# A change to a kernel

A Trainium2 kernel in raw Bass. Each change is traced through the code before it is run; then its result is given, and at the end why.

## The inputs

From the reference program:

~~~python
D_MODEL = 2048
BATCH = 1
SEQ = 256
DEPTH = 1
MIX_WIDTH = D_MODEL
RWKV_WIDTH = MIX_WIDTH // 2
CONV_WIDTH = MIX_WIDTH - RWKV_WIDTH
HEAD_DIM = 64
RWKV_HEADS = RWKV_WIDTH // HEAD_DIM
CONV_GROUPS = CONV_WIDTH // HEAD_DIM
CONV_K = 3
DECAY_LORA = max(32, int(round(1.8 * RWKV_WIDTH ** 0.5 / 32)) * 32)
AAA_LORA = max(32, int(round(1.8 * RWKV_WIDTH ** 0.5 / 32)) * 32)
GATE_LORA = max(32, int(round(0.6 * RWKV_WIDTH ** 0.8 / 32)) * 32)
RWKV_COLS = 3 * RWKV_WIDTH + DECAY_LORA + AAA_LORA + GATE_LORA
CONV_COLS = 3 * CONV_WIDTH
IN_COLS = RWKV_COLS + CONV_COLS
NORM_EPS = 1e-6
GN_EPS = 64e-5
PEER_HEADS = 8
N_KEYS = 128
N_EXPERTS = N_KEYS * N_KEYS
PEER_QUERY_DIM = 256
PEER_HALF = PEER_QUERY_DIM // 2
PEER_TOPK = 16
PEER_TOKEN_BLOCK = 128
kernel_name = 'hybrid_rwkv7_shortconv_peer_layer'
_drawn_inputs = setup_inputs
def setup_inputs(seed: int = 0) -> dict:
    key = jax.random.key(seed)
    ks = jax.random.split(key, 32)
    L, D = DEPTH, D_MODEL
    nrm = lambda k, shape, std: jax.random.normal(k, shape, jnp.float32) * std
    return {
        'x': nrm(ks[0], (BATCH, SEQ, D), 1.0),
        'c': nrm(ks[1], (BATCH, D), 1.0),
        'ada_w': nrm(ks[2], (L, D, 6 * D), 0.5 * D ** -0.5),
        'ada_b': nrm(ks[3], (L, 6 * D), 0.01),
        'pre_mix_w': 1.0 + nrm(ks[4], (L, D), 0.02),
        'post_mix_w': 1.0 + nrm(ks[5], (L, D), 0.02),
        'w_in': nrm(ks[6], (L, D, IN_COLS), D ** -0.5),
        'rwkv_mix': jax.random.uniform(ks[7], (L, RWKV_COLS), jnp.float32),
        'w0': -1.0 + nrm(ks[8], (L, RWKV_WIDTH), 0.5),
        'w_up': nrm(ks[9], (L, DECAY_LORA, RWKV_WIDTH), 0.1),
        'a0': nrm(ks[10], (L, RWKV_WIDTH), 0.1),
        'a_up': nrm(ks[11], (L, AAA_LORA, RWKV_WIDTH), 0.5 * AAA_LORA ** -0.5),
        'g_up': nrm(ks[12], (L, GATE_LORA, RWKV_WIDTH), GATE_LORA ** -0.5),
        'k_k': 0.85 + nrm(ks[13], (L, RWKV_WIDTH), 0.05),
        'k_a': 1.0 + nrm(ks[14], (L, RWKV_WIDTH), 0.05),
        'r_k': nrm(ks[15], (L, RWKV_HEADS, HEAD_DIM), 0.1),
        'ln_x_w': 1.0 + nrm(ks[16], (L, RWKV_WIDTH), 0.02),
        'ln_x_b': nrm(ks[17], (L, RWKV_WIDTH), 0.01),
        'conv_w': nrm(ks[18], (L, CONV_K, CONV_WIDTH), CONV_K ** -0.5),
        'conv_norm_w': 1.0 + nrm(ks[19], (L, CONV_WIDTH), 0.02),
        'w_out': nrm(ks[20], (L, MIX_WIDTH, D), MIX_WIDTH ** -0.5),
        'pre_ffn_w': 1.0 + nrm(ks[21], (L, D), 0.02),
        'post_ffn_w': 1.0 + nrm(ks[22], (L, D), 0.02),
        'w_q': nrm(ks[23], (L, D, PEER_HEADS * PEER_QUERY_DIM), D ** -0.5),
        'sub_keys_1': nrm(ks[24], (L, PEER_HEADS, N_KEYS, PEER_HALF), PEER_HALF ** -0.5),
        'sub_keys_2': nrm(ks[25], (L, PEER_HEADS, N_KEYS, PEER_HALF), PEER_HALF ** -0.5),
        'expert_u': nrm(ks[26], (L, N_EXPERTS, D), D ** -0.5),
        'expert_v': nrm(ks[27], (L, N_EXPERTS, D), (PEER_HEADS * PEER_TOPK) ** -0.5),
    }
def setup_inputs(seed=0):
    import zlib
    import numpy as np
    out = dict(_drawn_inputs(seed))
    spreads = {}
    factors = {'k_k': 2.943, 'ln_x_w': 3.373, 'ln_x_b': 5.758, 'post_ffn_w': 8.0}
    for name, (base, spread) in spreads.items():
        noise = np.random.default_rng([zlib.crc32(name.encode()), seed]).standard_normal(out[name].shape)
        drawn = base * np.exp(spread * noise) if base else spread * noise
        out[name] = __import__('jax').numpy.asarray(drawn.astype(out[name].dtype))
    for name, factor in factors.items():
        out[name] = (out[name] * factor).astype(out[name].dtype)
    return out
~~~

## The kernel

This version passes the check below. Parts that the changes do not touch are left out, as marked.

~~~python
from contextlib import ExitStack
import math
import numpy as np
import concourse.bass as bass
from concourse import mybir
ALU = mybir.AluOpType
ACT = mybir.ActivationFunctionType
AX = mybir.AxisListType
F32 = mybir.dt.float32
I32 = mybir.dt.int32
U32 = mybir.dt.uint32
BF16 = mybir.dt.bfloat16
P = 128
D = 2048
T = 256
TB = T // P
KC = D // P
VECS = 6
VEC_ORDER = (1, 0, 2, 3, 4, 5)
SL = 2048
RING = 8
GROUP = 512
KT = 4
TILES = KC // KT
ZS = T + 1
R, K, V, B, C, X_ = range(6)
WSLOTS = 6
LORA = 3
PAIRS = 8
PC = 16
MIX_R, MIX_K, MIX_V, W0, A0, K_K, K_A, R_K, LN_W, LN_B, CW0, CW1, CW2, CN = range(14)
CH = 64
NCH = T // CH
LEVELS = 6
DECAY = math.exp(-0.5)
HEADS, TOPK, NKEYS = 8, 16, 128
KTOP = HEADS * TOPK
ADA_SLOTS = 6
EG = 4
EW = D // EG
EK = KC // EG
EPOS = 8
A_BASE = 6
C_PMW, C_PFW, C_PG1, C_PG2, C_AB, C_C, C_ML, C_PP = 0, 16, 32, 48, 64, 160, 176, 180
NCOL = C_PP + PAIRS * PC
ACT_K = [k for k in range(KC) if k // 2 % 2 == 0]
VEC_K = [k for k in range(KC) if k // 2 % 2 == 1]
ACT_H = " ".join(f"h{k}" for k in ACT_K)
VEC_H = " ".join(f"h{k}" for k in VEC_K)
OUT_K = tuple(k for k in range(KC) if k % PAIRS != PAIRS - 1) + (PAIRS - 1, KC - 1)
OUT_BANKS = ((6, 7), (0, 1), (2, 3), (0, 1))
class Steps:
    def __init__(self, sem, names, lead=False):
        self.sem, self.names, self.per = sem, names.split(), len(names.split())
        assert len(set(self.names)) == self.per
        self.lead = self.per if lead else 0
        self.next = 0
    def at(self, name, i=0):
        return i * self.per + (self.lead + self.names.index(name) + 1)
    def done(self, ins, name):
        assert self.names[self.next % self.per] == name, (self.names[self.next % self.per], name)
        self.next += 1
        return ins.then_inc(self.sem, 1)
def build_layer(nc, x, cols, ada, w_in, w_tail, lora_up, keys,
                u_dense, u_rows, v_dense, v_rows, out):
    with ExitStack() as ctx:
        arena_size = 53200
        arena = ctx.enter_context(nc.sbuf_tensor("arena", [P, arena_size], F32))
        ps = ctx.enter_context(nc.psum_tensor("ps", [P, 4096], F32))
        top = [0]
        def take(n):
            a = top[0]
            top[0] += n
            assert top[0] <= arena_size, top[0]
            return a
        def view(a, *shape):
            n = int(np.prod(shape))
            v = arena[:, a:a + n]
            if len(shape) == 2:
                v = v.rearrange("p (a b) -> p a b", a=shape[0])
            if len(shape) == 3:
                v = v.rearrange("p (a b c) -> p a b c", a=shape[0], b=shape[1])
            return v
        def new(*shape):
            return view(take(int(np.prod(shape))), *shape)
        def sem(name):
            return ctx.enter_context(nc.semaphore(name))
        def bank(b, lo=0, hi=512):
            return ps[:, b * 512 + lo:b * 512 + hi]
        def pairs(b):
            return ps[:, b * 512:(b + 2) * 512].rearrange("p (a b) -> p a b", a=2)[:, :, 0:2 * (P + CH)].rearrange("p a (b c) -> p a b c", b=2)
        def bank3(b, n):
            return bank(b).rearrange("p (a b) -> p a b", a=n)
# ... lines 94 to 142 left out
        LT = new(NCH, P)
        LTm = [new(NCH, P) for _ in range(2)]
        X, XT, T1 = new(NCH, P), new(NCH, P), new(NCH, P)
        AKT = new(NCH, P)
        RBK = new(NCH, 2, CH)
        vtok, btok, ktok = new(NCH, P), new(NCH, P), new(NCH, P)
        UA = new(NCH, 2, P)
# ... lines 150 to 179 left out
        gsum, grec = new(HEADS), new(HEADS)
        idx = new(TB, KTOP)
        idx2T = new(T)
        ident_h = new(P // 2).bitcast(BF16)
        idx1_h = [new(KTOP // 2).bitcast(BF16) for _ in range(TB)]
        actv, wv = new(TB, KTOP), new(TB, KTOP)
        assert take(0) <= ring_at + 3 * SL
        row_at = take(0)
# ... lines 188 to 193 left out
        early_tile_u = [view(a, KU, P) for a in early_at]
        gate, idx1f, idx2f = (view(front_at + n * TB * KTOP, TB, KTOP) for n in range(3))
        val1T, wT = (view(front_at + (3 + n) * TB * KTOP, T) for n in range(2))
        q_slot = [ring[:, 7, :], view(yT_at, D), view(yT_at + D, D), gw1]
        total = [view(b * GV, GV) for b in range(TB)]
# ... lines 199 to 278 left out
        NADA = (VECS - 2) * KC
        def early_tile(q):
            n = q % ADA_SLOTS
            return (ring[:, WSLOTS + n, :], land[WSLOTS + n]) if n < 2 else (early[:, n - 2, :], early_land[n - 2])
        def early_free(eng, q):
            g, pos = divmod(q, EPOS)
            if pos == 0:
                eng.wait_ge(p0.sem, p0.at(f"w{g}"))
            eng.wait_ge(v0.sem, v0.at(f"d{g}_{pos}_1_1"))
        def sums(b):
            return ps[:, b * 5 * GROUP:b * 5 * GROUP + VD]
        def product_slot(j):
            n, m = len(u_tile), len(early_tile_u)
            if n <= j < n + m:
                return early_tile_u[j - n], early_u_land[j - n], 1
            i = j if j < n else j - m
            return u_tile[i % n], tile_land[i % n], i // n + 1
        def tile_of(a, n):
            return a[n] if isinstance(n, int) else a[bass.ds(n, 1)].rearrange("a p n -> p (a n)")
        @block.sync
        def _(sp):
# ... lines 300 to 317 left out
            def round_loads(i, last):
# ... lines 319 to 321 left out
                for t in range(8):
# ... lines 323 to 326 left out
                    if last and t < 6:
                        sp.wait_ge(w_used, LORA + 6 * PAIRS - WSLOTS + t + 1)
                        s = (LORA + t) % WSLOTS
                        sp.dma_start(ring[:, s, :], w_tail[t]).then_inc(land[s], 16)
                    if t < 6 or not last:
                        sp.wait_ge(ada_used, i * 8 + (2 + t - 1))
                        s = WSLOTS + t % 2
# ... lines 334 to 347 left out
            def query_tile(q):
                sp.dma_start(q_slot[q % len(q_slot)], w_tail[22 + q]).then_inc(q_land[q % len(q_slot)], 16)
            def product_tile(j):
                dst, landed, _ = product_slot(j)
                sp.dma_start(dst.rearrange("p a b -> p (a b)"), u_dense[j]).then_inc(landed, 16)
# ... lines 353 to 371 left out
                    product_tile(q + 2)
            for j in range(11, 4 + len(early_tile_u)):
                product_tile(j)
            for j in range(4 + len(early_tile_u), NKEYS):
                sp.wait_ge(tile_ps, j - 3 if j >= 8 + len(early_tile_u) else j - 3 - len(early_tile_u))
                product_tile(j)
            for j in range(NKEYS, 2 * NKEYS):
                sp.wait_ge(tile_ps, max(j - 3, NKEYS))
                if j == NKEYS + 3:
                    sp.wait_ge(u_dot, last_use(UROWS - 1))
                sp.dma_start(v_tile[j % len(v_tile)], v_dense[j - NKEYS]).then_inc(v_tile_land[j % len(v_tile)], 16)
                if j - 4 == NKEYS + (TB + 1) * D // P:
                    sp.wait_ge(stored, 16)
                    sp.dma_start(xf[:, :, :], rows_of(out)).then_inc(x_in, 16)
            for tb in range(TB):
                for h, c in enumerate(OUT_COLS):
                    sp.wait_ge(fin_v, 2 * tb + h + 1)
                    sp.dma_start(out[tb * P:(tb + 1) * P, c], xf[:, tb, c]).then_inc(stored, 16)
            sp.wait_ge(stored, 16 * (2 * TB + 1))
        @block.gpsimd
        def _(pool):
            nconst = [0]
            def const(ins):
                nconst[0] += 1
                ins.then_inc(consts, 1)
            def after():
                pool.wait_ge(consts, nconst[0])
            for t in (ident, lmask[:, :, :], m0T, bones):
                const(nc.gpsimd.memset(t, 0.0))
            for t in (ones, strict, incl):
                const(nc.gpsimd.memset(t, 1.0))
            const(nc.gpsimd.memset(bmean, 0.0))
            after()
            for v, n in ((1e-6, 0), (64e-5, 1), (1e-12, 2), (0.0, 3)):
                const(nc.gpsimd.memset(cst[:, n:n + 1], v))
            for h in range(2):
                after()
                const(nc.gpsimd.memset(bones[h * 64:h * 64 + 64, h * 64:h * 64 + 64], 1.0))
                const(nc.gpsimd.memset(bmean[h * 64:h * 64 + 64, h * 64:h * 64 + 64], 1.0 / 64))
            after()
            const(nc.gpsimd.affine_select(out=ident, in_=ident, compare_op=ALU.not_equal, fill=1.0, base=0,
                                          pattern=[[-1, P]], channel_multiplier=1))
            for m in range(LEVELS):
                size = 1 << m
                v = lmask[:, m, :].rearrange("p (q r) -> p q r", r=2 * size)[:, :, size:]
                const(nc.gpsimd.memset(v, 1.0))
                after()
                const(nc.gpsimd.affine_select(out=v, in_=v, compare_op=ALU.is_ge, fill=0.0, base=0,
                                              pattern=[[-2 * size, P // (2 * size)], [0, size]], channel_multiplier=1))
                after()
                const(nc.gpsimd.affine_select(out=v, in_=v, compare_op=ALU.is_ge, fill=0.0, base=size - 1,
                                              pattern=[[2 * size, P // (2 * size)], [0, size]], channel_multiplier=-1))
            v = m0T.rearrange("p (q r) -> p q r", r=2)[:, :, 0:1]
            const(nc.gpsimd.affine_select(out=v, in_=v, compare_op=ALU.not_equal, fill=1.0, base=-1,
                                          pattern=[[-2, P // 2], [0, 1]], channel_multiplier=1))
            v = strict.rearrange("p (h r) -> p h r", h=2)
            const(nc.gpsimd.affine_select(out=v, in_=v, compare_op=ALU.is_gt, fill=0.0, base=0,
                                          pattern=[[CH, 2], [1, CH]], channel_multiplier=-1))
            after()
            const(nc.gpsimd.affine_select(out=v, in_=v, compare_op=ALU.is_ge, fill=0.0, base=0,
                                          pattern=[[-CH, 2], [0, CH]], channel_multiplier=1))
            for h in range(2):
                v = incl[h * 64:h * 64 + 64, :]
                after()
                const(nc.gpsimd.affine_select(out=v, in_=v, compare_op=ALU.is_ge, fill=0.0, base=0,
                                              pattern=[[1, CH]], channel_multiplier=-1))
            assert nconst[0] == NCONST, nconst[0]
            after()
            pool.wait_ge(v0.sem, v0.at(f"d{EG - 1}_{EPOS - 1}_1_1"))
            for t in (ab, bb, kb, vb):
                nc.gpsimd.memset(t[:, :, :], 0.0).then_inc(zeroed, 1)
            nc.gpsimd.memset(u[:, 0:2], 0.0).then_inc(zeroed, 1)
            pool.wait_ge(zeroed, 5)
            tt = nc.gpsimd.tensor_tensor
            def next_a(j):
                for n, (name, d) in enumerate((("dr", dr), ("dk", dk), ("dv", dv))):
                    pool.wait_ge(z_out, j * 6 + (LORA + n + 1))
                    gn.done(tt(d, z[:, n, 0:T], z[:, n, 1:ZS], ALU.subtract), name)
                pool.wait_ge(vn.sem, vn.at("kkr", j))
                gn.done(tt(kk2, kkr, kkr, ALU.mult), "kk2")
            def next_b(j):
                pool.wait_ge(an.sem, an.at("Wi", j))
                pool.wait_ge(vn.sem, vn.at("kf", j))
                for h in range(2):
                    r = slice(h * 64, h * 64 + 64)
                    pool.wait_ge(gn.sem, gn.at(("kk2", "kb0")[h], j))
                    gn.done(tt(kb[r, :, r], kf[r, :].rearrange("p (c t) -> p c t", c=NCH),
                               Wi[r, :].rearrange("p (c t) -> p c t", c=NCH), ALU.mult), f"kb{h}")
                pool.wait_ge(gn.sem, gn.at("kb1", j))
                gn.done(tt(rt, zr.rearrange("p (c t) -> p c t", c=NCH), Wt.rearrange("p (c t) -> p c t", c=NCH), ALU.mult), "rt")
            def pool_round(i, last):
                pool.wait_ge(am.sem, am.at("lt", i))
                gm.done(tt(XT[:, :, :], LT[:, :, :], lmask[:, 0:1, :].broadcast_to([P, NCH, P]), ALU.mult), "XT0a")
                pool.wait_ge(gm.sem, gm.at("XT0a", i))
                gm.done(tt(XT[:, :, :], XT[:, :, :], ident.rearrange("p (a b) -> p a b", a=1).broadcast_to([P, NCH, P]), ALU.add), "XT0")
                for m in range(1, LEVELS):
                    if m > 2:
                        pool.wait_ge(pm.sem, pm.at(f"T1_{m - 2}", i))
                    gm.done(tt(LTm[m % 2][:, :, :], LT[:, :, :], lmask[:, m:m + 1, :].broadcast_to([P, NCH, P]), ALU.mult), f"m{m}")
                    if m == 1:
                        pool.wait_ge(z_out, i * 6 + (LORA + 6))
                        gm.done(tt(u[:, 2:], z[:, C, 1:ZS], z[:, X_, 1:ZS], ALU.mult), "u")
                    if m == 5:
                        pool.wait_ge(vm.sem, vm.at("c2", i))
                        gm.done(tt(cy, cy, z[:, B, 1:ZS], ALU.mult), "cyb")
                        pool.wait_ge(gm.sem, gm.at("cyb", i))
                        gm.done(tt(csq, cy, cy, ALU.mult), "csq")
                if not last:
                    next_a(i + 1)
                pool.wait_ge(vm.sem, vm.at("yc", i))
                gm.done(tt(y, yc, yc, ALU.mult), "sqy")
                if not last:
                    next_b(i + 1)
            next_a(0)
            next_b(0)
            with pool.Fori(0, 3) as it:
                for half in range(2):
                    pool_round(it * 2 + half, False)
            pool_round(6, False)
            pool_round(7, True)
            def gather(row, table, b, k, landed):
                nc.gpsimd.indirect_dma_start(
                    out=row, out_offset=None, in_=table[:, :],
                    in_offset=bass.IndirectOffsetOnAxis(ap=i32(idx[:, b, k:k + 1]), axis=0)).then_inc(landed, 16)
            pool.wait_ge(w_used, WOUT + 16 + 2)
            nc.gpsimd.iota(iota, [[1, P]], base=0, channel_multiplier=0, allow_small_or_imprecise_dtypes=True).then_inc(numbers, 1)
            nc.gpsimd.iota(minus_p, [[1, 1]], base=0, channel_multiplier=-1, allow_small_or_imprecise_dtypes=True).then_inc(numbers, 1)
            pool.wait_ge(w_used, WOUT + 16 + 5)
            def weigh(q):
                if q % (P // 4) == 0:
                    pool.wait_ge(wT_out, 4 * q // P + 1)
                if q >= len(pick_w):
                    pool.wait_ge(token_ps, q - len(pick_w) + 1)
                for i in POOL_TOKENS[4 * q // P]:
                    t = 4 * q + i
                    last = nc.gpsimd.tensor_scalar(pick_w[q % len(pick_w)][i], iota, idx2T[:, t:t + 1], wT[:, t:t + 1],
                                                   ALU.is_equal, ALU.mult)
                last.then_inc(pool_w, 1)
            for n in range(TB * KTOP):
                b, k = divmod(n, KTOP)
                if k % (2 * TOPK) == 0:
                    pool.wait_ge(picked, n // (2 * TOPK) + 1)
                if n >= UROWS:
                    pool.wait_ge(u_dot, n - UROWS + 1)
                gather(u_row[n % UROWS], u_rows, b, k, u_land[n % UROWS])
                if n >= WEIGH_AT:
                    weigh(n - WEIGH_AT)
            for n in range(TB * KTOP):
                b, k = divmod(n, KTOP)
                if n == 0:
                    pool.wait_ge(tile_ps, NKEYS)
                if n < UROWS:
                    pool.wait_ge(u_dot, min(last_use(UROWS - 1) + n, TB * KTOP))
                else:
                    pool.wait_ge(v_sum, n - len(v_row) + 1)
                gather(v_row[n % len(v_row)], v_rows, b, k, v_land[n % len(v_row)])
                if n == 0:
                    for q in range(TB * KTOP - WEIGH_AT, P // 4):
                        weigh(q)
                if n == len(v_row) - 1:
                    for q in range(P // 4, T // 4):
                        weigh(q)
        def ring_junk(b):
            return yT.rearrange("p a b -> p (a b)")[:, b * D:(b + 1) * D]
        @block.scalar
        def _(act):
            act.dma_start(colp, cols).then_inc(cols_in, 16)
            act.dma_start(xn[:, :, :], x.rearrange("(b p) n -> p b n", p=P)).then_inc(x_in, 16)
            act.wait_ge(cols_in, 16)
            a0.done(nc.scalar.activation(tmp16, colp[:, C_C:C_C + KC], ACT.Exp, scale=-1.0), "expc")
            act.wait_ge(x_in, 16)
            for b in range(TB):
                a0.done(nc.scalar.activation(ring_junk(b), xn[:, b, :], ACT.Square, accum_out=ss[:, b:b + 1]), f"sq{b}")
            act.wait_ge(consts, NCONST)
            act.wait_ge(a0.sem, a0.at("sq1"))
            a0.done(nc.scalar.activation(lns[:, 0:2], ss[:, 0:2], ACT.Ln, bias=cst[:, 0:1], scale=1.0 / D), "ln")
            act.wait_ge(a0.sem, a0.at("ln"))
            a0.done(nc.scalar.activation(rstd[:, 0:2], lns[:, 0:2], ACT.Exp, scale=-0.5), "exp")
            for k in range(0, KC, 2):
                act.wait_ge(p0.sem, p0.at(f"tr{k}"))
                a0.done(nc.scalar.activation(hT[:, k:k + 2, :], bank3((k // 2) % 4, 2), ACT.Copy), f"e{k}")
            for k in range(KC):
                act.wait_ge(v0.sem, v0.at(f"n{k // EK}"))
                act.wait_ge(a0.sem, a0.at(f"e{k - k % 2}"))
                a0.done(nc.scalar.activation(hT[:, k, :], hT[:, k, :], ACT.Identity,
                                             bias=modc[:, 1, k:k + 1], scale=s1c[:, k:k + 1]), f"h{k}")
            def z_copy(m, dst):
                act.wait_ge(w_used, m + 1)
                nc.scalar.activation(dst, bank(6 + z_bank[0] % 2, 0, T), ACT.Copy).then_inc(z_out, 1)
                z_bank[0] += 1
            def z_copy_first(m, dst):
                act.wait_ge(w_used, m + 1)
                nc.scalar.activation(dst, bank(m, 0, T), ACT.Copy).then_inc(z_out, 1)
            z_bank = [0]
            for n in range(LORA):
                z_copy_first(n, zl[:, n, 1:ZS])
            act.wait_ge(v0.sem, v0.at("ml2"))
            a0.done(nc.scalar.activation(tz[0:64, :], ml[0:64, 0, :], ACT.Tanh), "tanh")
            a0.done(nc.scalar.activation(tz[64:P, :], ml[64:P, 0, :], ACT.Copy), "za")
            a0.done(nc.scalar.activation(sgz[:, :, :], ml[:, 1:3, :], ACT.Tanh, scale=0.5), "tg")
            for n in range(3):
                z_copy_first(LORA + n, z[:, n, 1:ZS])
            nc.scalar.preload_act_table_set("natural_log_exp_and_others")
            A = nc.scalar.activation
            flat = lambda v: v.rearrange("p a b -> p (a b)")
            def next_a(j, par):
                act.wait_ge(pn.sem, pn.at("wa", j))
                act.wait_ge(vn.sem, vn.at("npp", j))
                an.done(A(ewa[:, 0, :], bank(0, 0, T), ACT.Exp, bias=npp[:, W0:W0 + 1], scale=-1.0), "ew")
                an.done(A(ewa[:, 1, :], bank(0, T), ACT.Exp, bias=npp[:, A0:A0 + 1], scale=-1.0), "ea")
                act.wait_ge(pn.sem, pn.at("g", j))
                an.done(A(gT[par], bank(1, 0, T), ACT.Copy), "gT")
                act.wait_ge(vn.sem, vn.at("zv", j))
                for h in range(2):
                    r = slice(h * 64, h * 64 + 64)
                    an.done(A(vb[r, :, r], zv[r, :].rearrange("p (c t) -> p c t", c=NCH), ACT.Copy), f"vb{h}")
            def next_b(j):
                act.wait_ge(vn.sem, vn.at("cs", j))
                an.done(A(Wt, cs, ACT.Exp, scale=-DECAY), "Wt")
                an.done(A(Wi, cs, ACT.Exp, scale=DECAY), "Wi")
                act.wait_ge(vn.sem, vn.at("cse", j))
                an.done(A(We, cse, ACT.Exp, scale=-DECAY), "We")
                act.wait_ge(pn.sem, pn.at("kks", j))
                an.done(A(rn, bank(1, 0, T), ACT.Ln, bias=cst[:, 2:3]), "lnk")
                act.wait_ge(an.sem, an.at("lnk", j))
                an.done(A(rn, rn, ACT.Exp, scale=-0.5), "rn")
            def act_round(i, par, last):
                tiles = [0]
                def copies(point):
                    while not last and tiles[0] < TILES_AT[point]:
                        t = tiles[0]
                        if t == 3:
                            act.wait_ge(gm.sem, gm.at("cyb", i))
                        z_copy(i * 6 + (LORA + 6 + t), z[:, t, 1:ZS])
                        tiles[0] += 1
                def step(name, out, in_, func, **kw):
                    am.done(A(out, in_, func, **kw), name)
                act.wait_ge(pm.sem, pm.at("lt", i))
                step("lt", LT.rearrange("p (a b) c -> p a b c", a=2), pairs(2)[:, :, :, 0:P], ACT.Copy)
                act.wait_ge(pm.sem, pm.at("vtr", i))
                step("vtok", flat(vtok), bank(0), ACT.Copy)
                act.wait_ge(pm.sem, pm.at("atr", i))
                step("atok", UA[:, :, 1, :], bank3(1, NCH), ACT.Copy)
                act.wait_ge(pm.sem, pm.at("btr", i))
                step("btok", flat(btok), bank(0), ACT.Copy)
                act.wait_ge(pm.sem, pm.at("ktr", i))
                step("ktok", flat(ktok), bank(1), ACT.Copy)
                act.wait_ge(pm.sem, pm.at("Xt0", i))
                step("X0", flat(X), bank(3), ACT.Copy)
                for m in range(1, LEVELS):
                    act.wait_ge(pm.sem, pm.at(f"T1_{m}", i))
                    step(f"T1_{m}", flat(T1), bank(2), ACT.Copy)
                    if m == 1:
                        step("u1", UA[:, :, 0, :], bank3(5, NCH), ACT.Copy)
                    copies(f"T1_{m}")
                    if m < LEVELS - 1:
                        act.wait_ge(pm.sem, pm.at(f"Xt{m}", i))
                        step(f"X{m}", flat(X), bank(3), ACT.Copy)
                act.wait_ge(pm.sem, pm.at("qp", i))
                step("qp1", QPb[:, 0:2, :, :].rearrange("p a b c -> p (a b c)"), bank(0), ACT.Copy)
                copies("qp")
                act.wait_ge(pm.sem, pm.at("f", i))
                for c in range(3):
                    w = (c + 1) * CH - 1
                    step(f"f{c}", Fw[:, c, :], bank(4, c * P, c * P + P), ACT.Copy, scale=Wt[:, w:w + 1])
                step("lnc", crs, bank(1, 0, T), ACT.Ln, bias=cst[:, 0:1])
                act.wait_ge(am.sem, am.at("lnc", i))
                step("rsc", crs, crs, ACT.Exp, scale=-0.5)
                copies("f")
                act.wait_ge(pm.sem, pm.at("y", i))
                step("y", y, bank(5, 0, T), ACT.Copy)
                copies("y")
                if not last:
                    next_a(i + 1, 1 - par)
                copies("wa")
                act.wait_ge(pm.sem, pm.at("var", i))
                step("lny", rsy, bank(5, 0, T), ACT.Ln, bias=cst[:, 1:2])
                act.wait_ge(am.sem, am.at("lny", i))
                step("rsy", rsy, rsy, ACT.Exp, scale=-0.5)
                if not last:
                    next_b(i + 1)
                copies("end")
            next_a(0, 0)
            z_copy(LORA + 3, z[:, 3, 1:ZS])
            next_b(0)
            for n in range(4, 6):
                z_copy(LORA + n, z[:, n, 1:ZS])
            with act.Fori(0, 3) as it:
                for half in range(2):
                    act_round(it * 2 + half, half, False)
            act_round(6, 0, False)
            act_round(7, 1, True)
            act.wait_ge(p2.sem, p2.at("gate1"))
            a2.done(nc.scalar.activation(gw1, ps[:, 1024:3072], ACT.Copy), "gw1")
            def mix_square(g, b):
                if g or b:
                    act.wait_ge(m_sq, 2 * g + b)
                nc.scalar.activation(junk[:, 0:GROUP], bank(OUT_BANKS[g][b]), ACT.Square, accum_out=ss[:, b * 4 + g:b * 4 + g + 1]).then_inc(m_sq, 1)
            for g in range(3):
                act.wait_ge(w_used, WOUT + 4 * (g + 1))
                for b in range(TB):
                    mix_square(g, b)
            for b in range(TB):
                act.wait_ge(w_used, WOUT + 16) if b else act.wait_ge(first_block, 1)
                mix_square(3, b)
                act.wait_ge(v2.sem, v2.at(f"sb{b}"))
                act.wait_ge(m_sq, 7 + b)
                a2.done(nc.scalar.activation(lns[:, 2 + b:3 + b], ss[:, 4 * b + 3:4 * b + 4], ACT.Ln, bias=bias[:, b:b + 1], scale=1.0 / D), f"lnm{b}")
                act.wait_ge(a2.sem, a2.at(f"lnm{b}"))
# ... lines 681 to 720 left out
            def one_hot(q):
                act.wait_ge(spread, q + 1)
                if q >= 2:
                    act.wait_ge(turned, q - 1)
                h = hot[q % 2].rearrange("p a b -> p (a b)")
                nc.scalar.activation(h, bank(0), ACT.Abs, bias=minus_p).then_inc(hot_out, 1)
                act.wait_ge(hot_out, 2 * q + 1)
                nc.scalar.activation(h, h, ACT.Relu, bias=ones[:, 0:1], scale=-1.0).then_inc(hot_out, 1)
            def by_token(q):
                b, t = divmod(4 * q, P)
                return dense[:, b, :, t:t + 4, :]
            def keep_turned(q):
                act.wait_ge(turned, q + 1)
                nc.scalar.activation(by_token(q), bank(7).rearrange("p (t k e) -> p k t e", t=4, e=2), ACT.Copy).then_inc(turn_out, 1)
            def keep_weights(q):
                act.wait_ge(token_ps, q + 1)
                nc.scalar.activation(by_token(q), bank(token_bank(q)).rearrange("p (t k e) -> p k t e", t=4, e=2), ACT.Copy).then_inc(token_out, 1)
            def gelu(b):
                act.wait_ge(act_done, b + 1)
                nc.scalar.activation(wv[:, b, :], actv[:, b, :], ACT.Gelu).then_inc(gelu_done, 1)
            def square(src, col, w):
                nc.scalar.activation(squares[:, 0:w], src, ACT.Square, accum_out=ss[:, col:col + 1]).then_inc(fin_a, 1)
            def norm(b, n):
                act.wait_ge(fin_a, n)
                nc.scalar.activation(ss[:, 14 + b:15 + b], ss[:, 8 + b:9 + b], ACT.Identity, bias=ss[:, 12 + b:13 + b]).then_inc(fin_a, 1)
                act.wait_ge(fin_a, 4 * (b + 1))
                nc.scalar.activation(lns[:, 12 + b:13 + b], ss[:, 14 + b:15 + b], ACT.Ln, bias=cst[:, 0:1], scale=1.0 / D).then_inc(fin_a, 1)
                act.wait_ge(fin_a, 4 * (b + 1) + 1)
                nc.scalar.activation(rstd[:, 12 + b:13 + b], lns[:, 12 + b:13 + b], ACT.Exp, scale=-0.5).then_inc(fin_a, 1)
# ... lines 750 to 768 left out
            act.wait_ge(tile_ps, NKEYS + 2 * D // P)
            act.wait_ge(v_sum, KTOP)
            square(total[0], 12, GV)
            act.wait_ge(fin_a, 1)
# ... lines 773 to 777 left out
            norm(0, 2)
            act.wait_ge(v_sum, TB * KTOP)
            square(total[1], 13, GV)
            norm(1, 7)
        @block.tensor
        def _(pe):
            mm = nc.tensor.matmul
            def columns(v, out_bank, at):
                for k in range(KC):
                    last = mm(bank(out_bank, at + k, at + k + 1), v[:, k * P:(k + 1) * P], ones[:, 0:1], start=True, stop=True)
                return last
# ... lines 789 to 802 left out
            def turn_sums(g):
                pe.wait_ge(v0.sem, v0.at(f"d{g}_{EPOS - 1}_1_1"))
                for v in range(2):
                    for c in range(EK):
                        last = mm(bank(6 + g % 2, v * EK + c, v * EK + c + 1), early_acc[:, g % 2, v, c * P:(c + 1) * P], ones[:, 0:1],
                                  start=False, stop=True, skip_group_check=True)
                p0.done(last, f"c{g}")
            def early_projection(k):
                pe.wait_ge(a0.sem, a0.at(f"h{k}"))
                for m in range(LORA + 3):
                    if k % (KC // 2) == 0:
                        pe.wait_ge(land[m], 16 * (k // (KC // 2) + 1))
                    mm(bank(m, 0, T), ring[:, m, k * P:(k + 1) * P], hT[:, k, :], start=(k == 0), stop=False)
# ... lines 816 to 837 left out
            def quarter(slot, b, q):
                eighth(slot, b, 2 * q)
                return eighth(slot, b, 2 * q + 1)
            def eighth(slot, b, e):
                w = ring[:, slot, :].rearrange("p (a b) -> p a b", a=KC)
                for k in range(2 * e, 2 * e + 2):
                    last = mm(bank(b, 0, T), w[:, k, :], hT[:, k, :], start=(k == 0), stop=(k == KC - 1))
                return last
# ... lines 846 to 867 left out
            def next_b(j):
                pe.wait_ge(gn.sem, gn.at("kk2", j))
                pe.wait_ge(an.sem, an.at("gT", j))
                pn.done(mm(bank(1, 0, T), bones, kk2, start=True, stop=True), "kks")
            def turn_half(h):
                for k in range(KC // 2):
                    last = nc.tensor.transpose(bank(2 + k // 4, k % 4 * P, k % 4 * P + P),
                                               acc[:, (h * KC // 2 + k) * P:(h * KC // 2 + k + 1) * P], ident)
                last.then_inc(mod_sum, 1)
            def out_block(g, n, b):
                m = WOUT + 4 * g + n // KT
                if n % KT == 0 and b == 0:
                    pe.wait_ge(land[m % WSLOTS], 16 * (m // WSLOTS + 2))
                w = ring[:, m % WSLOTS, n % KT * GROUP:(n % KT + 1) * GROUP]
                return mm(bank(OUT_BANKS[g][b]), yT[:, OUT_K[n], b * P:(b + 1) * P], w, start=(n == 0), stop=(n == KC - 1))
            def out_chunk(g, n):
                m = WOUT + 4 * g + n // KT
                for b in range(TB):
                    last = out_block(g, n, b)
                if n % KT == KT - 1:
                    last.then_inc(w_used, 1)
            def pe_round(i, par, last_round):
                S = pm
# ... lines 891 to 908 left out
                def blocks(b, l, r, name):
                    for c in range(NCH):
                        last = mm(bank(b, c * P, c * P + P), l[:, c, :], r[:, c, :], start=True, stop=True)
                    S.done(last, name)
                def turned(b, t, name):
                    for c in range(NCH):
                        last = nc.tensor.transpose(bank(b, c * P, c * P + P), t[:, c, :], ident)
                    S.done(last, name)
# ... lines 917 to 1040 left out
            def rows(col, banks):
                for k in range(KC):
                    last = mm(bank(banks[k // 4], k % 4 * P, k % 4 * P + P), col[:, k:k + 1].broadcast_to([P, P]), ident, start=True, stop=True)
                return last
# ... lines 1045 to 1067 left out
            def turn_normed(b, k):
                return nc.tensor.transpose(bank(k // 2, k % 2 * T + b * P, k % 2 * T + b * P + P), mixrow[:, b, k * P:(k + 1) * P], ident)
# ... lines 1070 to 1092 left out
            def h_rows(b, at):
                for k in range(KU, KC):
                    last = nc.tensor.transpose(ps[:, at + (k - KU) * P:at + (k - KU + 1) * P], h2T[:, k, b * P:(b + 1) * P], ident)
                return last
# ... lines 1097 to 1119 left out
            def spread_keys(q):
                if q >= 1:
                    pe.wait_ge(hot_out, 2 * q - 1)
                for i in range(4):
                    b, t = divmod(4 * q + i, P)
                    last = mm(bank(0, i * P, (i + 1) * P), ident_h[:, t:t + 1].broadcast_to([P, P]), idx1_h[b], start=True, stop=True)
                last.then_inc(spread, 1)
# ... lines 1127 to 1136 left out
            def turn_one_hot(q):
                pe.wait_ge(turn_out, q) if q else pe.wait_ge(idxT_out, 1)
                for i in range(4):
                    last = nc.tensor.transpose(bank(7, i * P, (i + 1) * P), hot[q % 2][:, i, :], ident)
                last.then_inc(turned, 1)
            def turn_products(b):
                pe.wait_ge(picked_out, (b + 1) * P)
                nc.tensor.transpose(bank(1 - b, 2 * P, 3 * P), val1T[:, b * P:(b + 1) * P], ident).then_inc(valT_ps, 1)
            def turn_weights(b):
                pe.wait_ge(wv_done, b + 1)
                nc.tensor.transpose(bank(1 - b, 3 * P, 4 * P), wv[:, b, :], ident).then_inc(wT_ps, 1)
            def token_weights(q):
# ... lines 1149 to 1156 left out
                last.then_inc(token_ps, 1)
            pe.wait_ge(u_dot, KTOP)
            spread_keys(0)
            for q in range(T // 4):
# ... lines 1161 to 1188 left out
        def _(dve):
            V = nc.vector
# ... lines 1191 to 1198 left out
            def ada_tile(dst, slot, k):
                if k == 0:
                    ins = ts(dst, ring[:, slot, :], silu_c[:, 0:1], None, ALU.mult)
                else:
                    ins = stt(dst, ring[:, slot, :], silu_c[:, k:k + 1], dst, ALU.mult, ALU.add)
                ins.then_inc(ada_used, 1)
# ... lines 1205 to 1222 left out
            def early_columns(g):
                b, c = 6 + g % 2, slice(g * EK, (g + 1) * EK)
                dve.wait_ge(p0.sem, p0.at(f"c{g}"))
                v0.done(tt(modc[:, 0, c], bank(b, 0, EK), colp[:, C_AB + g * EK:C_AB + (g + 1) * EK], ALU.add), f"m{g}")
                dve.wait_ge(v0.sem, v0.at(f"m{g}"))
                v0.done(stt(s1c[:, c], modc[:, 0, c], 1.0, colp[:, C_PMW + g * EK:C_PMW + (g + 1) * EK], ALU.add, ALU.mult), f"s{g}")
                v0.done(tt(modc[:, 1, c], bank(b, EK, 2 * EK), colp[:, C_AB + KC + g * EK:C_AB + KC + (g + 1) * EK], ALU.add), f"n{g}")
# ... lines 1230 to 1296 left out
            def reduce_half(h, i):
                dve.wait_ge(mod_sum, i + h)
                V.tensor_reduce(modt[:, h * KC // 2:(h + 1) * KC // 2], ps[:, 1024:2048].rearrange("p (a b) -> p a b", b=P),
                                AX.X, ALU.add).then_inc(mod_red, 1)
            def vec_round(i, par, last):
                S = vm
# ... lines 1303 to 1305 left out
                def modulation():
                    n = tile[0]
                    k = 8 * par + n
                    dve.wait_ge(land[WSLOTS + n % 2], i * 64 + 16 * (A_BASE + n // 2 + 1))
                    if k:
                        dve.wait_ge(ada_used, i * 8 + n)
                    ada_tile(acc, WSLOTS + n % 2, k)
                    tile[0] += 1
# ... lines 1314 to 1385 left out
            def mix_gate(g, b):
                c = slice(g * GROUP, (g + 1) * GROUP)
                dve.wait_ge(m_sq, 2 * g + b + 1)
                tt(mixrow[:, b, c], bank(OUT_BANKS[g][b]), gw1[:, c], ALU.mult).then_inc(m_out, 1)
# ... lines 1390 to 1421 left out
            nr = [0]
            def r(ins):
                nr[0] += 1
                return ins.then_inc(vr, 1)
            def settle():
                dve.wait_ge(vr, nr[0])
            NEG = -3.0e38
            def top16(src, vals, where, rep, between):
                r(V.max(vals[:, 0:8], src))
                settle()
                r(V.max_index(where[:, 0:8], vals[:, 0:8], src))
                r(V.match_replace(rep, vals[:, 0:8], src, NEG))
                between()
                settle()
                r(V.max(vals[:, 8:16], rep))
                between()
                settle()
                r(V.max_index(where[:, 8:16], vals[:, 8:16], rep))
            def route(b, g, between=lambda: None):
                dve.wait_ge(sc_out, 2 * g + b + 1)
                for c in range(4):
                    top16(scores[b][:, 4 * g + c, :], v16[:, c, :], u32(iu[:, c, :]), repl[:, c * NKEYS:(c + 1) * NKEYS], between)
                settle()
                r(V.tensor_copy(i16[:, :, :], u32(iu[:, :, :])))
                wide = lambda v: v.rearrange("p (a b) -> p a b", b=1).broadcast_to([P, TOPK, TOPK])
                deep = lambda v: v.rearrange("p (a b) -> p a b", a=1).broadcast_to([P, TOPK, TOPK])
                for h in range(2):
                    r(tt(cand[:, h, :].rearrange("p (a b) -> p a b", a=TOPK), wide(v16[:, 2 * h, :]), deep(v16[:, 2 * h + 1, :]), ALU.add))
                settle()
                for h in range(2):
                    top16(cand[:, h, :], topv[:, h, :], u32(pos[:, h, :]), repl[:, h * 256:(h + 1) * 256], between)
                settle()
                r(ts(u32(hi_u[:, :, :]), u32(pos[:, :, :]), 4, None, ALU.logical_shift_right))
                r(ts(u32(lo_u[:, :, :]), u32(pos[:, :, :]), 15, None, ALU.bitwise_and))
                settle()
                r(V.tensor_copy(hi_f[:, :, :], u32(hi_u[:, :, :])))
                r(V.tensor_copy(lo_f[:, :, :], u32(lo_u[:, :, :])))
                settle()
                gb = gate[:, b, g * 2 * TOPK:(g + 1) * 2 * TOPK].rearrange("p (h k) -> p h k", h=2)
                tt(gb, topv[:, :, :], topv[:, :, 0:1].broadcast_to([P, 2, TOPK]), ALU.subtract).then_inc(gates, 1)
                own = slice(g * 2 * TOPK, (g + 1) * 2 * TOPK)
                for half, sel, dst in ((0, hi_f, idx1f), (1, lo_f, idx2f)):
                    for h in range(2):
                        r(tt(eq[:, h * TOPK:(h + 1) * TOPK, :], wide(sel[:, h, :]), deep(iota16), ALU.is_equal))
                    settle()
                    for h in range(2):
                        e = eq[:, h * TOPK:(h + 1) * TOPK, :]
                        r(tt(e, e, deep(i16[:, 2 * h + half, :]), ALU.mult))
                    between()
                    settle()
                    if half:
                        r(V.tensor_copy(idx1_h[b][:, own], idx1f[:, b, own]))
                    r(V.tensor_reduce(dst[:, b, own], eq[:, :, :], AX.X, ALU.add))
                    settle()
                stt(i32(idx[:, b, own]), idx1f[:, b, own], float(NKEYS), idx2f[:, b, own], ALU.mult, ALU.add).then_inc(picked, 1)
            def gate_sums(b):
                dve.wait_ge(ar, 4 * (b + 1))
                gb = gate[:, b, :].rearrange("p (h k) -> p h k", h=HEADS)
                r(V.tensor_reduce(gsum, gb, AX.X, ALU.add))
                settle()
                r(V.reciprocal(grec, gsum))
                settle()
                r(tt(gb, gb, grec.rearrange("p (a b) -> p a b", b=1).broadcast_to([P, HEADS, TOPK]), ALU.mult))
                settle()
            def dots(lo, hi):
                for n in range(lo, hi):
                    b, k = divmod(n, KTOP)
                    if n == EARLY:
                        dve.wait_ge(h_ps, 1)
                    row = u_row[n % UROWS]
                    dve.wait_ge(u_land[n % UROWS], 16 * (n // UROWS + 1))
                    h = junk[:, 0:GU] if n < EARLY else ps[:, b * GU:(b + 1) * GU]
                    stt(row, row, 1.0, h, ALU.mult, ALU.mult, accum_out=actv[:, b, k:k + 1]).then_inc(u_dot, 1)
            def pick(q):
                dve.wait_ge(y_ps, q + 1)
                for i in range(4):
                    t = 4 * q + i
                    keyed = bank(5 + q % 2, i * P, (i + 1) * P)
                    stt(keyed, iota, idx2T[:, t:t + 1], keyed, ALU.is_equal, ALU.mult, accum_out=val1T[:, t:t + 1]).then_inc(picked_out, 1)
            dve.wait_ge(w_used, WOUT + 16 + 2)
            r(V.tensor_copy(ident_h, ident))
            dve.wait_ge(numbers, 2)
            route(0, 0)
            dve.wait_ge(a2.sem, a2.at("rows"))
            ndot, calls = [0], [0]
            def some_dots():
                calls[0] += 1
                if calls[0] % 14 % 4 != 3:
                    dots(ndot[0], ndot[0] + 2)
                    ndot[0] += 2
            for c in range(1, 8):
                route(c // 4, c % 4, some_dots)
            dots(ndot[0], LATE)
            ndot[0] = LATE
            def activations(b):
                dve.wait_ge(u_dot, (b + 1) * KTOP)
                dve.wait_ge(valT_ps, b + 1)
                tt(actv[:, b, :], bank(1 - b, 2 * P, 3 * P), actv[:, b, :], ALU.add).then_inc(act_done, 1)
            def weights(b):
                dve.wait_ge(gelu_done, b + 1)
                tt(wv[:, b, :], wv[:, b, :], gate[:, b, :], ALU.mult).then_inc(wv_done, 1)
            def keep_weights(b):
                dve.wait_ge(wT_ps, b + 1)
                V.tensor_copy(wT[:, b * P:(b + 1) * P], bank(1 - b, 3 * P, 4 * P)).then_inc(wT_out, 1)
            def weigh(q):
                if q % (P // 4) == 0:
                    dve.wait_ge(wT_out, 4 * q // P + 1)
                if q >= len(pick_w):
                    dve.wait_ge(token_ps, q - len(pick_w) + 1)
                for i in range(4):
                    t = 4 * q + i
                    if i not in POOL_TOKENS[4 * q // P]:
                        last = ts(pick_w[q % len(pick_w)][i], iota, idx2T[:, t:t + 1], wT[:, t:t + 1], ALU.is_equal, ALU.mult)
                last.then_inc(vec_w, 1)
            nsum = [0]
            def add_row():
                n = nsum[0]
                b, k = divmod(n, KTOP)
                dve.wait_ge(v_land[n % len(v_row)], 16 * (n // len(v_row) + 1))
                row, w = v_row[n % len(v_row)], wv[:, b, k:k + 1]
                if k == 0:
                    dve.wait_ge(wv_done, b + 1)
                    ts(total[b], row, w, None, ALU.mult).then_inc(v_sum, 1)
                else:
                    dve.wait_ge(v_sum, n)
                    stt(total[b], row, w, total[b], ALU.mult, ALU.add).then_inc(v_sum, 1)
                nsum[0] += 1
            def gate_sums_of(b):
                dve.wait_ge(tile_ps, 2 * NKEYS)
                tt(ff[b][:, 0:VD], sums(b), gw2[:, 0:VD], ALU.mult).then_inc(gated, 1)
            def gate_total(b):
                dve.wait_ge(v_sum, (b + 1) * KTOP)
                tt(ff[b][:, VD:], total[b], gw2[:, VD:], ALU.mult).then_inc(gated, 1)
            def finish(b):
                dve.wait_ge(fin_a, 4 * (b + 1) + 2)
                dve.wait_ge(gated, 3 + b)
                dve.wait_ge(x_in, 48)
                for c in OUT_COLS:
                    stt(xf[:, b, c], ff[b][:, c], rstd[:, 12 + b:13 + b], xf[:, b, c], ALU.mult, ALU.add).then_inc(fin_v, 1)
            dve.wait_ge(idxT_out, 1)
            for q in range(T // 4):
                pick(q)
                if q in (2, 4):
                    gate_sums(q // 2 - 1)
                if q == P // 4:
                    activations(0)
                if q == P // 4 + 2:
                    weights(0)
                if q == P // 4 + 3:
                    keep_weights(0)
                dots(ndot[0], ndot[0] + 1)
                ndot[0] += 1
                if q >= P // 4 + LAG - 1:
                    weigh(q - P // 4 - LAG + 1)
            assert ndot[0] == TB * KTOP
            activations(1)
            for q in range(P // 4 - LAG + 1, P // 4):
                if q == P // 4 - 1:
                    weights(1)
                weigh(q)
            keep_weights(1)
            for q in range(P // 4, T // 4):
                weigh(q)
            while nsum[0] < TB * KTOP - 2:
                if nsum[0] == KTOP + P // 2:
                    dve.wait_ge(tile_ps, NKEYS + (TB + 2) * D // P)
                    dve.wait_ge(gw2_out, 2)
                    gate_total(0)
                add_row()
            gate_sums_of(1)
            dve.wait_ge(fin_a, 2)
            gate_sums_of(0)
            while nsum[0] < TB * KTOP:
                add_row()
            gate_total(1)
            finish(0)
            finish(1)
NCONST = 40
WOUT = LORA + 6 * PAIRS
FILL_AT = dict(atr=2, ktr=4, Xt0=5, T1_1=6, X1=7, Xt1=9, T1_2=10, X2=11, Xt2=13, T1_3=14, X3=15, Xt3=17, T1_4=18, X4=19, Xt4=21, T1_5=22, X5=24,
               qp=26, f=28, s2=30, s3=32, y=34, wa=38, end=48)
OUT_AT = dict(atr=0, ktr=0, Xt0=0, T1_1=1, X1=2, Xt1=2, T1_2=3, X2=4, Xt2=4, T1_3=5, X3=6, Xt3=6, T1_4=7, X4=8, Xt4=8, T1_5=9, X5=10,
              qp=10, f=11, s2=12, s3=12, y=12, wa=13, end=14)
TILES_AT = {"T1_1": 0, "T1_2": 1, "T1_3": 1, "T1_4": 2, "T1_5": 2, "qp": 3, "f": 3, "y": 4, "wa": 4, "end": 6}
KU = 7
GU = D - KU * P
UROWS = 6
VD = 8 * P
GV = D - VD
EARLY = 48
LATE = TB * KTOP - 64
LAG = 5
WEIGH_AT = LATE + 40
POOL_TOKENS = ((2, 3), (3,))
OUT_COLS = (slice(0, VD), slice(VD, D))
def last_use(s):
    return TB * KTOP - (TB * KTOP - 1 - s) % UROWS
def token_bank(q):
    return 1 if q < P // 4 - LAG else 5 + q % 2 if q < P // 4 else 2 + q % 3
def token_before(q):
    if q < P // 4 - LAG:
        return q
    if q < P // 4:
        return q - 1 if q >= P // 4 - LAG + 2 else 0
    return q - 2 if q >= P // 4 + 3 else 0
def kernel(x, c, ada_w, ada_b, pre_mix_w, post_mix_w, w_in, rwkv_mix, w0, w_up, a0, a_up, g_up, k_k, k_a, r_k,
           ln_x_w, ln_x_b, conv_w, conv_norm_w, w_out, pre_ffn_w, post_ffn_w, w_q, sub_keys_1, sub_keys_2,
           expert_u, expert_v):
    import concourse.bacc as bacc
    from concourse.bass_utils import run_bass_kernel_spmd as run
    f = lambda a: np.asarray(a)
    as_cols = lambda v: v.reshape(-1, P).T
    RW = 1024
    lora0 = 3 * RW
    wi = f(w_in)[0]
    ab = f(ada_b)[0].reshape(VECS, D)
    mix = f(rwkv_mix)[0]
    lmix = np.zeros(384, np.float32)
    lmix[:288] = mix[lora0:lora0 + 288]
    per = [mix[0:RW], mix[RW:2 * RW], mix[2 * RW:3 * RW], f(w0)[0], f(a0)[0], f(k_k)[0], f(k_a)[0], f(r_k)[0].reshape(-1),
           f(ln_x_w)[0], f(ln_x_b)[0], f(conv_w)[0, 0], f(conv_w)[0, 1], f(conv_w)[0, 2], f(conv_norm_w)[0],
           np.zeros(RW, np.float32), np.zeros(RW, np.float32)]
    pp = np.stack([as_cols(v) for v in per], 2).reshape(P, PAIRS * PC)
    cols = np.concatenate([as_cols(f(pre_mix_w)[0]), as_cols(f(pre_ffn_w)[0]), as_cols(f(post_mix_w)[0]), as_cols(f(post_ffn_w)[0]),
                           *(as_cols(ab[v]) for v in VEC_ORDER), as_cols(f(c)[0]), as_cols(lmix), np.zeros((P, 1), np.float32), pp], 1)
    ada = f(ada_w)[0].reshape(KC, P, VECS, D).transpose(2, 0, 1, 3)[list(VEC_ORDER)]
    ada = np.concatenate([ada[:2].reshape(2, EPOS, 2, P, EG, EW).transpose(4, 1, 3, 2, 0, 5).reshape(2 * KC, P, D),
                          ada[2:].reshape((VECS - 2) * KC, P, D)])
    def tiles(w, width, order=tuple(range(KC))):
        n = w.shape[1] // width
        return w.reshape(KC, P, n, width)[list(order)].reshape(TILES, KT, P, n, width).transpose(3, 0, 2, 1, 4).reshape(n * TILES, P, KT * width)
    lw = np.zeros((D, 384), np.float32)
    lw[:, :288] = wi[:, lora0:lora0 + 288]
    six = np.concatenate([wi[:, :lora0], wi[:, lora0 + 288:]], 1).reshape(D, 6, PAIRS, P).transpose(0, 2, 1, 3).reshape(D, 6 * PAIRS * P)
    w_main = np.concatenate([lw, six], 1).reshape(KC, P, WOUT, P).transpose(2, 1, 0, 3).reshape(WOUT, P, KC * P)
    up = np.zeros((4, P, RW), np.float32)
    up[0, 0:64] = f(w_up)[0]
    up[1, 64:P] = f(a_up)[0]
    up[2] = f(g_up)[0, 0:P]
    up[3, 0:32] = f(g_up)[0, P:]
    lora_up = up.reshape(4, P, PAIRS, P).transpose(2, 1, 0, 3).reshape(PAIRS, P, 4 * P)
    keys = np.stack([f(sub_keys_1)[0], f(sub_keys_2)[0]], 1).reshape(KC, NKEYS, P).transpose(2, 0, 1).reshape(P, KC * NKEYS)
    eu, ev = f(expert_u)[0], f(expert_v)[0]
    arrays = {
        "x": f(x)[0], "cols": cols, "ada": ada, "w_in": w_main,
        "w_tail": np.concatenate([tiles(f(w_out)[0], GROUP, OUT_K), tiles(f(w_q)[0], GROUP)]),
        "lora_up": lora_up, "keys": keys,
        "u_dense": eu[:, :KU * P].reshape(NKEYS, NKEYS, KU, P).transpose(1, 3, 2, 0).reshape(NKEYS, P, KU * NKEYS),
        "u_rows": eu[:, KU * P:],
        "v_dense": ev[:, :VD].reshape(NKEYS, NKEYS, VD), "v_rows": ev[:, VD:],
    }
    nc = bacc.Bacc("TRN2", target_bir_lowering=False, num_devices=1)
    ins, aps = {}, []
    for name, a in arrays.items():
        ins["in_" + name] = np.ascontiguousarray(a)
        aps.append(nc.dram_tensor("in_" + name, a.shape, F32, kind="ExternalInput").ap())
    out = nc.dram_tensor("out_0", (T, D), F32, kind="ExternalOutput").ap()
    build_layer(nc, *aps, out)
    r = run(nc, [ins], core_ids=[0])
    return r.results[0]["out_0"].reshape(1, T, D)
~~~

## The check

Each version is built for the chip and then run in the instruction-level simulator with its race detector on. The run must end, and the outputs must be finite and agree with the reference within bounds. A version can fail by a data race, a semaphore race, a deadlock, NaN or inf, wrong values, a read of memory that it has not written, or a refusal by the build. The simulator fills memory that was never written with NaN and refuses most reads of bytes that still belong to an earlier tile.

## Change 1, to the kernel above

~~~diff
--- before.py
+++ after.py
@@ -519,15 +519,14 @@
             for n in range(TB * KTOP):
                 b, k = divmod(n, KTOP)
                 if n == 0:
+                    for q in range(TB * KTOP - WEIGH_AT, P // 4):
+                        weigh(q)
                     pool.wait_ge(tile_ps, NKEYS)
                 if n < UROWS:
                     pool.wait_ge(u_dot, min(last_use(UROWS - 1) + n, TB * KTOP))
                 else:
                     pool.wait_ge(v_sum, n - len(v_row) + 1)
                 gather(v_row[n % len(v_row)], v_rows, b, k, v_land[n % len(v_row)])
-                if n == 0:
-                    for q in range(TB * KTOP - WEIGH_AT, P // 4):
-                        weigh(q)
                 if n == len(v_row) - 1:
                     for q in range(P // 4, T // 4):
                         weigh(q)
@@ -1569,8 +1568,9 @@
                     weights(0)
                 if q == P // 4 + 3:
                     keep_weights(0)
-                dots(ndot[0], ndot[0] + 1)
-                ndot[0] += 1
+                if q < P // 4 or q % 4:
+                    dots(ndot[0], ndot[0] + 1)
+                    ndot[0] += 1
                 if q >= P // 4 + LAG - 1:
                     weigh(q - P // 4 - LAG + 1)
             assert ndot[0] == TB * KTOP
@@ -1609,9 +1609,9 @@
 VD = 8 * P
 GV = D - VD
 EARLY = 48
-LATE = TB * KTOP - 64
+LATE = TB * KTOP - 56
 LAG = 5
-WEIGH_AT = LATE + 40
+WEIGH_AT = LATE + 36
 POOL_TOKENS = ((2, 3), (3,))
 OUT_COLS = (slice(0, VD), slice(VD, D))
 def last_use(s):
~~~

### Trace

1. The diff, hunk by hunk.
 - Pool, second gather loop: the `weigh(q)` loop for `range(TB * KTOP - WEIGH_AT, P // 4)` moves ahead of `tile_ps`, `u_dot` and the first `v_row` gather. It touches `pick_w`, `iota`, `idx2T`, `wT`, `token_ps` and `pool_w`.
 - Vector pick loop: the single dot is skipped when q >= 32 and q % 4 == 0. It touches `u_row`, `actv`, `u_land` and `u_dot`.
 - Constants: `LATE` goes from 192 to 200 and `WEIGH_AT` from 232 to 236.

2. Is every dot still issued? `route` calls `between` 14 times: two in each of six `top16`, two in the halves. `calls[0] % 14 % 4 != 3` drops three, so a route gives 22 dots and seven give 154. `dots(ndot[0], LATE)` runs 154..199. The loop adds 32 for q = 0..31 and 24 for q = 32..63. 200 + 56 = 256, which meets `assert ndot[0] == TB * KTOP`.

3. When is each dot made? Dot 200+q falls at q for q < 32. Afterwards dot 232+i falls at q = 33 + 4*(i//3) + i%3: dot 232 at 33, 234 at 35, 235 at 37, 249 at 55, 251 at 58, 255 at 63. Formerly dot n fell at q = n-192, so none is later than before. An omitted reader waiting on `u_dot` is therefore not pushed later in the Vector sequence.

4. Can the early gathers supply dots 192..199 before any pick? Gather n waits `u_dot` >= n-5 and `picked` >= n//32+1. Gather 199 needs `picked` 7 and dot 193; all eight routes have been issued by then. The first Pool `weigh` is at n = 236, so nothing from the pick loop holds these gathers.

5. Does `weigh(0)` on Pool block a gather that Vector needs before `wT_out`? Gather 236 precedes it and needs dot 230, at q = 30. `keep_weights(0)` runs at q = 35 before dot 234; it needs dots through 233, hence gathers through 233 only. Those gathers precede `weigh(0)`. No cycle.

6. Does Pool's `weigh(m)` fall behind Vector's, with PE waiting for both? Pool does m = 0..19 after gather 236+m, which needs dot 230+m. Vector does m at q = 36+m, after that trip's dot.
 - m = 0: dot 230 at q = 30 against 36.
 - m = 5: dot 235 at 37 against 41.
 - m = 14: dot 244 at 49 against 50.
 - m = 17, 18, 19: dots at 53, 54, 55 against 53, 54, 55, the dot issued first.
 Pool's prerequisite is always issued before Vector's own `weigh(m)`.

7. What of m = 20..31? Gather 255 needs dot 249 at q = 55, while Vector's `weigh(20)` is at 56. The moved loop follows gather 255 directly, without awaiting `u_dot` 252, which is dot 251 at q = 58. It still covers 20..31 once, and the later loop covers 32..63, so `pool_w` gets 64 increments in order.

8. Can the wait `token_ps >= q - len(pick_w) + 1` starve a dot? `weigh(m)` stands before gather 237+m. Dot 237 falls at q = 39, 240 at 43, 243 at 47, 255 at 63. The token m-len needs Vector's `weigh` at q = 36+m-len, earlier than those trips for any positive length. `token_weights` and the PE loop are partly left out; no printed line makes that token wait for the later dot.

9. Does the moved loop read or overwrite something `tile_ps` protected? Weigh 0..23 formerly ran before that wait too. The slots of `pick_w` are selected modulo its length and reuse is guarded by `token_ps`. Vector fills the same slots without a `tile_ps` wait in `weigh`. For t < 128, `wT` is ordered by `wT_out` >= 1 at q = 0; Vector awaited `idxT_out` before producing it. The declaration of `pick_w` is left out, so its address is not judged.

10. Could waiting for tokens before v gather 0 deadlock? Token 31-len needs Vector's `weigh`, and `weights(1)` needs `gelu_done`. `add_row`, the first printed consumer of `v_land`, comes after all Vector weighs. Previously only gather 0 preceded these weighs. Its row overwrite keeps both waits, with `u_dot` 252 for the first slot.

11. PSUM and results: dots for b = 1 read columns 1152..2303, banks 2 to 4. Tokens 27..31 use banks 5 and 6, and tokens 32 onward use 2 to 4. Vector's `weigh(32)` still follows the last dot in its queue, which the Trainium skill's PSUM page calls strict FIFO. `activations(1)` waits for all 256 dots. The skipped trips remove no wait besides the dot's own `u_land`, and each dot retains its slot and count.

12. Weighing: dot totals agree, every Pool prerequisite precedes its Vector counterpart, and moved accesses keep their guards. The riskiest new access is Pool's write of `pick_w` for 24..31 before `tile_ps`; `pool.wait_ge(token_ps, q - len(pick_w) + 1)` guards the reuse. The remaining doubt is the omitted PE order. The forecast is a pass.

Verdict before the run: it passes the check (chance of passing: 90 in 100).

### Result

The version passed the check. It also gave the right result on a Trainium2 chip.

## Why change 1 passed

A near version deadlocked:

~~~text
DeadlockException: Deadlock detected!
simulate(): machine quiescent with 18 timeline(s) still parked — deadlock:
  core 0 I-13329: parked on SemWait { wait: SyncWait { sync_type: semaphore, id: 187, ant_name: Some("key_rows_ready"), wait_mode: sem_ge_imm, wait_value: Some(59), wait_reg: None }, receive_overhead_ns: 7 }
  core 0 I-2508: parked on SemWait { wait: SyncWait { sync_type: semaphore, id: 162, ant_name: Some("u_row_multiplied"), wait_mode: sem_ge_imm, wait_value: Some(252), wait_reg: None }, receive_overhead_ns: 8 }
[cut]
~~~

From that version to this one:

~~~diff
--- before.py
+++ after.py
@@ -520,4 +520,6 @@
                 b, k = divmod(n, KTOP)
                 if n == 0:
+                    for q in range(TB * KTOP - WEIGH_AT, P // 4):
+                        weigh(q)
                     pool.wait_ge(tile_ps, NKEYS)
                 if n < UROWS:
@@ -526,7 +528,4 @@
                     pool.wait_ge(v_sum, n - len(v_row) + 1)
                 gather(v_row[n % len(v_row)], v_rows, b, k, v_land[n % len(v_row)])
-                if n == 0:
-                    for q in range(TB * KTOP - WEIGH_AT, P // 4):
-                        weigh(q)
                 if n == len(v_row) - 1:
                     for q in range(P // 4, T // 4):
~~~

The weak place is Pool's `weigh(q)` for q = 20..31. With `WEIGH_AT` = 236, the u gathers carry only q = 0..19. In the near version, q = 20..31 came after v gather 0, behind `pool.wait_ge(u_dot, min(last_use(UROWS - 1) + n, TB * KTOP))`, which is `u_dot` >= 252.

The 252nd dot is dot 251, issued in Vector's trip q = 58 after `pick(58)`. That pick waits `y_ps` >= 59. The message shows both ends: `u_row_multiplied` at 252 and `key_rows_ready` at 59. Their names and values match `u_dot` and `y_ps`. The link between them is likely PE waiting for Pool's share of token 20 or a token close after it before issuing key rows 58; those PE lines are left out.

Here the `range(TB * KTOP - WEIGH_AT, P // 4)` loop stands before the waits on `tile_ps` and `u_dot`, so it follows gather 255. That gather needs only `u_dot` >= 250, dot 249 at q = 55, before Vector's own `weigh(20)` at q = 56.

The original kernel had Pool's loop after v gather 0 too. There `WEIGH_AT` = 232 left only q = 24..31 behind it, dot 251 fell at q = 59, and Vector's `weigh(24)` at q = 60. The deciding rule is in the code: a wait holds everything behind it on its queue.

The trace in hindsight. Step 7 decided it: weighs 20..31 follow gather 255 "without awaiting `u_dot` 252, which is dot 251 at q = 58". Step 6 supports it for 0..19. 

Step 9 left the address of `pick_w` open. Steps 8 and 12 left the PE order open, because `token_weights` and the PE loop are partly left out. The passing run settles both for this version in the simulator. The correct chip result is separate evidence for the chip.

To carry over. When dots are rescheduled and per-token work is interleaved with gathers on one queue, recount which token shares end up behind a wait for a late dot, and compare that dot's trip with the trip in which the other engine's share is issued.
